# A change to a kernel

A Trainium2 kernel in raw Bass. Each change is traced through the code before it is run; then its result is given, and at the end why.

## The inputs

From the reference program:

~~~python
D_MODEL = 1024
BATCH = 1
SEQ = 256
DEPTH = 1
GRID_W = 64
CTX_LEN = 256
EPS = 1e-6
N_MOD = 6
D_HY = 512
HY_ORDER = 2
HY_BANDS = 16
HY_EMB = 1 + 2 * HY_BANDS
HY_FFN = 64
HY_DECAY_TARGET = 1e-2
HY_FAST_PCT = 0.3
HY_SLOW_PCT = 1.5
NA_HEADS = 8
HEAD_DIM = 64
D_NA = NA_HEADS * HEAD_DIM
WIN_ROWS = 8
WIN_COLS = 16
ROPE_THETA = 10000.0
NEG_INF = -1e30
PEER_HEADS = 8
PEER_N_KEYS = 128
PEER_N_EXPERTS = PEER_N_KEYS * PEER_N_KEYS
PEER_TOPK = 16
PEER_D_KEY = 256
PEER_D_HALF = PEER_D_KEY // 2
PEER_BLOCK = 128
COL_HY = 0
COL_Q = COL_HY + 3 * D_HY
COL_K = COL_Q + D_NA
COL_V = COL_K + D_NA
COL_G_HY = COL_V + D_NA
COL_G_NA = COL_G_HY + D_MODEL
N_PROJ = COL_G_NA + D_MODEL
DEPTH_2 = 2
N_HEADS = 8
HEAD_DIM_2 = 128
N_KV_HEADS = 2
Q_PER_KV = N_HEADS // N_KV_HEADS
ATTN_WIDTH = N_HEADS * HEAD_DIM_2
KV_WIDTH = N_KV_HEADS * HEAD_DIM_2
IDX_HEADS = 8
IDX_DIM = 64
TOPK_MAX = 256
Q_BLOCK = 128
ROPE_THETA_2 = 500000.0
ROPE_FRACTION = 4
SSD_EXPAND = 2
SSD_HEAD_DIM = 64
def setup_inputs(seed=0):
    out = dict(first_inputs(seed))
    for name, value in second_inputs(seed + 1).items():
        if name != "x":
            out[name + "_2"] = value
    return out
def setup_inputs(seed=0):
    import zlib
    import numpy as np
    out = dict(_drawn_inputs(seed))
    spreads = {}
    factors = {'q_norm_g': 5.428,
     'k_norm_g': 4.98,
     'na_rpb': 13.408,
     'ssd_conv_b_2': 4.934,
     'ssd_norm_w_2': 3.517,
     'ffn_conv_b_2': 5.364,
     'norm_final_w_2': 8.05,
     'hy_sin_freq': 3.373,
     'norm_ffn_w_2': 4.513}
    for name, (base, spread) in spreads.items():
        noise = np.random.default_rng([zlib.crc32(name.encode()), seed]).standard_normal(out[name].shape)
        drawn = base * np.exp(spread * noise) if base else spread * noise
        out[name] = jnp.asarray(drawn.astype(out[name].dtype))
    for name, factor in factors.items():
        out[name] = (out[name] * factor).astype(out[name].dtype)
    return out
~~~

## The kernel

This version passes the check below. Parts that the changes do not touch are left out, as marked.

~~~python
import math
from contextlib import ExitStack
import numpy as np
import concourse.bass as bass
from concourse import mybir
from concourse.alu_op_type import AluOpType as ALU
ACT = mybir.ActivationFunctionType
F32 = mybir.dt.float32
F32R = mybir.dt.float32r
I32 = mybir.dt.int32
U32 = mybir.dt.uint32
AX = mybir.AxisListType.X
P = 128
SEQ, D = 256, 1024
TT = SEQ // P
KD = D // P
# ... lines 17 to 19 left out
D_HY, NA_HEADS, HD = 512, 8, 64
# ... lines 21 to 24 left out
LAYERS, H2, HD2, KVH = 2, 8, 128, 2
# ... lines 26 to 29 left out
FFN = 2816
FT = FFN // P
# ... lines 32 to 76 left out
    L = SEQ
# ... lines 78 to 115 left out
def lay_out(i):
# ... lines 117 to 147 left out
    o["qk_g"] = np.concatenate([i["q_norm_g"][0], i["k_norm_g"][0]])[None]
# ... lines 149 to 178 left out
    o["w2_qkv"] = np.stack([chunked(pick(l, ("q", "ki")), 2, 512) for l in range(LAYERS)])
    o["w2_small"] = np.stack([chunked(pick(l, ("ki", "z"), ("dt", "ga")), 8, 104) for l in range(LAYERS)])
    o["w2_z"] = np.stack([chunked(pick(l, ("z", "xbc")), 2, 512) for l in range(LAYERS)])
    o["w2_xbc"] = np.stack([chunked(pick(l, ("xbc", "dt")), 8, P) for l in range(LAYERS)])
    o["w2_g"] = np.stack([chunked(pick(l, ("ga", "end")), 2, 512) for l in range(LAYERS)])
    o["w2_pa"] = np.stack([chunked(i["w_proj_attn_2"][l], 2, 512) for l in range(LAYERS)])
    o["w2_ps"] = np.stack([chunked(i["w_proj_ssd_2"][l], 2, 512) for l in range(LAYERS)])
    o["w2_o"] = np.stack([chunked(i["w_out_2"][l], 2, 512) for l in range(LAYERS)])
    up = i["ffn_w_up_2"].reshape(LAYERS, D, 2, FT // 2, 2 * P).transpose(0, 1, 3, 2, 4).reshape(LAYERS, D, 2 * FFN)
    o["w2_up"] = np.stack([chunked(up[l], 8, P) for l in range(LAYERS)])
    dn = i["ffn_w_down_2"]
    o["w2_dn"] = np.stack([chunked(dn[l], 1, D) for l in range(LAYERS)])
    return {k: np.ascontiguousarray(v) for k, v in o.items()}, {"consts": w_c, "hyc": w_h, "cols": w_v, "hyw": w_w}
NA_BANKS = {"gate": (0, 1), "nas": (2, 3, 4, 5), "nap": (6, 7), "nao": (6, 7)}
def psum_banks(order):
    bank, before, held, r = {}, {}, [0] * BANKS, 0
    for name, i in order:
        if name.endswith(".dn"):
# ... lines 197 to 202 stand in the diff
            r = 2 if name == "gate" else r
        else:
            b, r = r, (r + 1) % BANKS
        bank[(name, i)], before[(name, i)] = b, held[b]
        held[b] += 1
    return bank, before
def psum_order():
    g = []
    add = lambda name, n=1, first=0: g.extend((name, first + i) for i in range(n))
# ... lines 212 to 230 left out
    for h in range(1, NA_HEADS + 1):
# ... lines 232 to 238 left out
        g.append(("nao", h - 1))
    add("mix", 6, 2), add("mT", 4), add("gb", 2), add("mT", 4, 4), add("wout", 4)
# ... lines 241 to 249 left out
    add("acc", 2), add("L0.hTt", 4), add("acc", 2, 2), add("L0.hTt", 4, 4)
    for l in range(LAYERS):
        L = f"L{l}."
        if l:
            add(L + "hTt", 8)
# ... lines 255 to 267 left out
        for i in range(0, SSD_G * TT, 2):
            if i:
                g.extend([(L + "y", i - 1), (L + "yo", i - 1)])
            g.extend([(L + "gate", i), (L + "gate", i + 1), (L + "y", i)])
        i = SSD_G * TT
# ... lines 273 to 279 stand in the diff
FIRST_CHUNKS, CONTEXT_AT, SPECTRA_AT = 2, (3, 4, 5, 6), (7, 9)
def context_ks(m):
# ... lines 282 to 287 stand in the diff
LATE_AT = [4, 4, 5, 6, 9, 10, 12, 12]
def weight_order(turn):
    w = []
    def rows(name, out, n, groups, k_parts=4, l=None, first=0, split=True, width=CHUNK,
             last_by_tile=False):
        for j in range(n):
            a, b = groups(j)
            for k in range(k_parts):
                ends = k == k_parts - 1
                if last_by_tile and j == n - 1 and k == k_parts - 2:
                    w.append((name, l, first + j * k_parts + k, width, turn[(out, b)] + 1, False, split))
                    continue
                w.append((name, l, first + j * k_parts + k, width, turn[(out, b)] + 1 if ends else turn[(out, a)],
                          ends, split))
    def features(name, out, n, l=None):
        w.extend((name, l, j, CHUNK, turn[(out, j)] + 1, True, True) for j in range(n))
# ... lines 304 to 307 left out
    for h in range(1, NA_HEADS + 1):
        for k in range(2):
            kp, c = 2 * ((h - 1) % 2) + k, (h - 1) // 2
            done = turn[("nap", 2 * h - 2)] if kp < 2 else turn[("gate", 2 * c)] if kp == 2 else turn[("gate", 2 * c + 1)] + 1
            w.append(("w_in", None, 12 + 4 * c + kp, CHUNK, done, kp == 3, True))
        w.extend(("w_adaT", None, DOTS_PER_HEAD * (h - 1) + i, CHUNK, turn[("nao", h - 1)] + 1, True, False)
# ... lines 314 to 318 left out
    for n in reversed(range(LATE_DOTS)):
        w.insert(at + LATE_AT[n], ("w_adaT", None, ADA_DOTS - LATE_DOTS + n, CHUNK, turn[LATE_AFTER[n]] + 1, True, False))
    for m in range(16):
        w.append(("w_pq", None, m, CHUNK, turn[("pq", m)] + 1, True, True))
    for l in range(LAYERS):
        L = f"L{l}."
# ... lines 325 to 331 left out
        rows("w2_o", L + "wo", 2, two, l=l, last_by_tile=True)
        for c in range(FT // 2 + 1):
            if c < FT // 2:
                w.extend(("w2_up", l, 4 * c + m, CHUNK, turn[(L + "up", 4 * c + m)] + 1, True, True) for m in range(4))
            for k in range(2 * c - 2, 2 * c):
                if k >= 0:
                    last = k == FT - 1
                    done = ("dn", 3) if c == FT // 2 else ("up", 4 * c + 3)
                    w.append(("w2_dn", l, k, CHUNK, turn[(L + done[0], done[1])] + (last or c < FT // 2), last, True))
# ... lines 341 to 353 left out
def build(nc, d, where, out):
    ctx = ExitStack()
    sb = lambda n, cols, rows=P, dt=F32: ctx.enter_context(nc.sbuf_tensor(n, [rows, cols], dt))
    order = psum_order()
    turn = {g: n for n, g in enumerate(order)}
    assert len(turn) == len(order)
    bank_of, before_of = psum_banks(order)
    wplan = weight_order(turn)
# ... lines 362 to 368 stand in the diff
        pass
    w_hi = ctx.enter_context(nc.sbuf_tensor("w_hi", [P, SPLIT_RING, CHUNK], F32R))
    w_lo = ctx.enter_context(nc.sbuf_tensor("w_lo", [P, SPLIT_RING, CHUNK], F32R))
    a_parts = ctx.enter_context(nc.sbuf_tensor("a_parts", [P, 2, 2 * KD, SEQ], F32R))
    a_hi, a_lo = a_parts[:, 0], a_parts[:, 1]
    SPLIT_END = 2 * SPLIT_RING * CHUNK
    x = ctx.enter_context(nc.sbuf_tensor("x_rows", [P, TT, D], F32))
    n_c = sum(n for _, n in where["consts"].values())
    n_v = sum(n for _, n in where["cols"].values())
# ... lines 378 to 386 left out
    def V(name, j=0, n=1):
        a, _ = where["cols"][name]
        return cols[:, a + j:a + j + n]
# ... lines 390 to 423 left out
    def S(name):
        if name not in sems:
            sems[name] = ctx.enter_context(nc.semaphore(name))
        return sems[name]
    psum_filled = S("psum_filled")
    bank_read = [S(f"bank_read{b}") for b in range(BANKS)]
    weights_in = [S(f"weights_in{r}") for r in range(RING)]
    second_block = [w[0] for w in wplan].index("w2_qkv")
    weights_used = S("weights_used")
    hi_ready = S("weights_hi_ready")
    lo_ready = S("weights_lo_ready")
    lo_ready_v = S("weights_lo_ready_vector")
# ... lines 436 to 441 stand in the diff
        who, count = low_turn[n]
        return (lo_ready_v if who == "vector" else lo_ready), count
    dot_turn = {c: n for n, c in enumerate(c for c, w in enumerate(wplan) if w[0] == "w_adaT")}
    def used(c):
        if c in dot_turn:
            return S("ada_dots"), dot_turn[c] + 1
        return (psum_filled, wplan[c][4]) if wplan[c][5] else (weights_used, inner_turn[c] + 1)
    class SplitStream:
        def __init__(self, step):
            self.step, self.n = step, 0
        def before(self, n):
            while self.n < len(split_chunks):
# ... lines 454 to 457 left out
                if max(wplan[f][4] for f in freed) > n or (c >= second_block and n <= turn[("acc", 3)]):
# ... lines 459 to 466 left out
    chunk_at = {w[:3]: c for c, w in enumerate(wplan)}
    def weights_upto(eng, name, l, i):
        streams[id(eng)].upto(chunk_at[(name, l, i)])
    def due(eng, name, i):
        if id(eng) in streams:
            streams[id(eng)].before(turn[(name, i)])
    def bank(name, i):
        return psum[:, bank_of[(name, i)], :]
    def wait_filled(eng, name, i):
        due(eng, name, i)
        eng.wait_ge(psum_filled, turn[(name, i)] + 1)
    def read_value(name, i):
        return bank_read[bank_of[(name, i)]], before_of[(name, i)] + 1
    def wait_read(eng, name, i):
        due(eng, name, i)
        eng.wait_ge(*read_value(name, i))
    hyc_n = sum(n for _, n in where["hyc"].values())
    hyw_n = sum(n for _, n in where["hyw"].values())
    A_K = hyc_n
    A_G = A_K + 5120
# ... lines 487 to 502 left out
    A_FT = A_F + 4096
# ... lines 504 to 510 left out
    xs = area(A_FT + 2048, TT, D)
# ... lines 512 to 526 left out
    qk_g = area(A_G, 2 * HD)
# ... lines 528 to 647 left out
    def row_b(name, a, n):
        return d[name][0:1, a:a + n].to_broadcast([P, n])
# ... lines 650 to 656 left out
    def _(sp):
# ... lines 658 to 677 left out
    def _(pe):
        state = {"turn": 0, "chunk": 0}
        def open_(name, i, early=False):
            if not early:
                assert turn[(name, i)] == state["turn"], (name, i, order[state["turn"]])
                state["turn"] += 1
            if before_of[(name, i)]:
                pe.wait_ge(bank_read[bank_of[(name, i)]], before_of[(name, i)])
            return bank(name, i)
        def close(ins):
            ins.then_inc(psum_filled, 1)
        def take(name, l=None):
            while state["chunk"] in dot_turn:
                state["chunk"] += 1
            c = state["chunk"]
            assert wplan[c][:2] == (name, l), (wplan[c], name, l)
            state["chunk"] += 1
            if c not in split_turn:
                pe.wait_ge(weights_in[c % RING], 16 * (c // RING + 1))
                return wring[:, c % RING, :]
            n, width = split_turn[c], wplan[c][3]
            pe.wait_ge(*low_done(n))
            return w_hi[:, n % SPLIT_RING, 0:width], w_lo[:, n % SPLIT_RING, 0:width]
# ... lines 701 to 703 left out
        mm = lambda o, a, b, start, stop: nc.tensor.matmul(o, a, b, start=start, stop=stop, skip_group_check=True)
# ... lines 705 to 751 left out
        def feature_mm(name, l, out_, i, ready=None):
# ... lines 753 to 757 left out
        def feature_halves(name, l, out_, i, ready=None):
            w = take(name, l)
            o = open_(out_, i)
            for k in range(KD):
                if ready:
                    ready(k)
                mm(o.rearrange("p (a b) -> p a b", b=SEQ), w[0][:, k * P:(k + 1) * P], a_parts[:, :, k, :], k == 0, False)
                m = mm(o[:, 0:SEQ], w[1][:, k * P:(k + 1) * P], a_hi[:, k, :], False, k == KD - 1)
            close(m)
        def transposes(name, i, srcs):
            o = open_(name, i)
            for j, s in enumerate(srcs):
                n = s.shape[0]
                m = nc.tensor.transpose(o[0:s.shape[-1], j * n:(j + 1) * n], s, ident[0:n, 0:n])
            close(m)
        tile = lambda t: slice(t * P, (t + 1) * P)
        def tiles_turned(name, n):
            o = []
            for t in range(TT):
                for k in range(KD):
                    if not t:
                        o.append(open_(name, k))
                    if k % 4 == 0:
                        pe.wait_ge(S("tile_scaled"), 4 * n + 2 * t + k // 4 + 1)
                    m = nc.tensor.transpose(o[k][:, tile(t)], xs[:, t, tile(k)], ident)
                    if t:
                        close(m)
# ... lines 785 to 871 left out
        for m_ in range(FIRST_CHUNKS, 12):
# ... lines 873 to 978 left out
        wait_read(pe, "nao", NA_HEADS - 1)
        wait_read(pe, "nao", NA_HEADS - 2)
# ... lines 981 to 988 left out
        columns_of_rows("w_out", None, [("wout", 0), ("wout", 1)], [0, 0], early=True,
                        before=lambda: merged_turned("mT", merged, 1, 2), ready=lambda k: wait_read(pe, "mT", k))
# ... lines 991 to 1015 left out
                transposes(L + "hTt", 4 * t + q, [xs[:, t, tile(2 * q + j)] for j in range(2)])
        def first_columns(l, second_tile):
            L, ws = f"L{l}.", []
            o = open_(L + "qkv", 0, early=True)
            for kp in range(4):
# ... lines 1021 to 1023 left out
                wait_read(pe, L + "hTt", kp)
# ... lines 1025 to 1028 left out
            for kp in range(4):
                wait_read(pe, L + "hTt", 4 + kp)
# ... lines 1031 to 1053 left out
        for l in range(LAYERS):
            L = f"L{l}."
            if l:
                pe.wait_ge(S("tile_scaled"), 10)
                tile_turned(L, 0)
            def second_tile():
                pe.wait_ge(*((S("tile_scaled"), 12) if l else (S("scaled"), 3)))
# ... lines 1061 to 1122 left out
            def decay_sums():
                pe.wait_ge(S("adt_ready"), l + 1)
                o = open_(L + "acs", 0)
                for c in range(TT):
                    mm(o[:, 32 * c:32 * c + 32], upto, adt[:, 32 * c:32 * c + 32], c == 0, False)
                close(mm(o[:, 64:96], ones, adt[:, 0:32], False, True))
# ... lines 1129 to 1141 left out
            for c in range(TT):
                o = open_(L + "cb", c)
                for g in range(4):
                    m = mm(o[:, tile(g)], xbcT[:, 16 + g, tile(c)], xbcT[:, 20 + g, tile(c)], g == 0, g == 3)
                close(m)
            wait_read(pe, L + "Brow", 0)
            def states():
                pe.wait_ge(S("xdec_ready"), l + 1)
                for g in range(4):
                    close(mm(open_(L + "st", g), Brow[:, tile(g)], Xdec[:, 512 * g:512 * g + 512], True, True))
            def ssd_out(i):
                g, c = i // TT, i % TT
                pe.wait_ge(S("decay_ready"), 8 * l + i + 1)
                o = open_(L + "y", i)
                for h in range(HPG):
                    m = mm(o[:, SSD_P * h:SSD_P * (h + 1)], Lm[:, i % 2, tile(h)],
                           Xdt[:, c, 512 * g + SSD_P * h:512 * g + SSD_P * (h + 1)], h == 0, h == HPG - 1)
                close(m)
                if c:
                    wait_read(pe, L + "st", g)
                    close(mm(open_(L + "yo", i), xbcT[:, 20 + g, tile(c)], st[:, g, :], True, True))
            for i in range(0, SSD_G * TT, 2):
                columns_of_rows("w2_g", l, [(L + "gate", i), (L + "gate", i + 1)], [0, 0], early=True,
# ... lines 1165 to 1171 left out
            for m_ in range(16):
                pe.wait_ge(S("y_ready"), 4 * l + m_ // 4 + 1)
                transposes(L + "yT", m_, [X[:, t, tile(m_)] for t in range(TT)])
            columns_of_rows("w2_ps", l, [(L + "ps", 0), (L + "ps", 1)], [0, 0], 8,
                            ready=lambda k: wait_read(pe, L + "yT", k))
            columns_of_rows("w2_ps", l, [(L + "ps", 2), (L + "ps", 3)], [0, 0], 8, early=True,
                            before=lambda: merged_turned(L + "mT", merged2, 0, 3 + 2 * l))
            columns_of_rows("w2_o", l, [(L + "wo", 0), (L + "wo", 1)], [0, 0], early=True,
# ... lines 1180 to 1193 stand in the diff
                    for n in DOWN_ORDER:
                        for k, w in zip((FT - 2, FT - 1), last_two):
                            m = rows_mm(down[n], GLU_AT + k % GLU_RING, 1, n % 2, w, 512, False, k == FT - 1,
                                        at=512 * (n // 2))
                            if k == FT - 2 and n == 3:
                                m.then_inc(weights_used, 1)
                        close(m)
                    break
                for k in range(2 * c - 2, 2 * c) if c else ():
                    w = take("w2_dn", l)
# ... lines 1204 to 1208 left out
            state["turn"] += 4
    @block.scalar
    def _(act):
# ... lines 1212 to 1216 left out
        def weights_high(n, c):
# ... lines 1218 to 1222 left out
            width = wplan[c][3]
            a.reaches(A(w_hi[:, n % SPLIT_RING, 0:width], wring[:, c % RING, 0:width], ACT.Copy), hi_ready, n + 1)
        streams[id(act)] = SplitStream(weights_high)
        def read_high(name, i, out_, in_, **kw):
            wait_filled(act, name, i)
            a.reaches(A(out_, in_, ACT.Copy, **kw), S("read_high"), hi_turn[(name, i)] + 1)
        def read_out(name, i, out_, in_, func=ACT.Copy, **kw):
            wait_filled(act, name, i)
            a.reaches(A(out_, in_, func, **kw), *read_value(name, i))
        def norm_std(n, at, srcs, squares):
# ... lines 1233 to 1235 left out
            a.reaches(A(std[:, at:at + TT], ss[:, at:at + TT], ACT.Sqrt, scale=1.0 / D, bias=K("epscol")),
                     S("std_ready"), n + 1)
        def norm_tiles(n, halves, ready):
            a.done(A(lnw[:, 0:1], K("epscol"), ACT.Sqrt))
            summed = []
            for i in halves:
# ... lines 1242 to 1246 left out
                a.done(A(xs[:, t, half], x[:, t, half], ACT.Square, accum_out=part))
# ... lines 1248 to 1268 left out
        def ada_row_out(ch):
            if ch >= 2:
                act.wait_ge(psum_filled, turn[("adaT", ch - 2)] + 1)
            act.wait_ge(psum_filled, turn[("ada", ch)] + 1)
# ... lines 1273 to 1276 left out
        def spectrum_out(o_, parts):
            for i in parts:
                f, kind = i % 2, i // 2
                act.wait_ge(psum_filled, turn[("dftf", 4 * o_ + i)] + 1)
# ... lines 1281 to 1285 left out
        def spectrum_end(o_):
            act.wait_ge(psum_filled, turn[("nyq", o_)] + 1)
# ... lines 1288 to 1316 left out
        for m_ in range(12):
            wait_filled(act, "zhy", m_)
            a.reaches(A(zcT[:, m_, :], bank("zhy", m_)[:, 0:SEQ], ACT.Identity, bias=hy_bias[:, m_:m_ + 1],
                        scale=V("cw", 12 + m_)), S("hy_first_tap"), m_ + 1)
# ... lines 1321 to 1347 left out
        def na_turned(h):
            if h >= 1:
                wait_filled(act, "nao", h - 1)
# ... lines 1351 to 1359 left out
        for h in range(NA_HEADS + 1):
            if h < NA_HEADS:
                for t in range(TT):
                    due(act, "nas", 2 * h + t)
# ... lines 1364 to 1369 left out
                for t in range(TT):
                    i = 2 * h + t
                    act.wait_ge(S("na_inverse"), i + 1)
                    a.reaches(A(nap[h % 2][:, t, :], nap[h % 2][:, t, :], ACT.Copy, scale=ainv[:, i:i + 1]),
# ... lines 1374 to 1381 left out
        weights_upto(act, "w_hy_out", None, 3)
        gates_out((6, 7))
        weights_upto(act, "w_na_out", None, 3)
        weights_upto(act, "w_out", None, 2)
        for k in range(KD):
            if k == KD // 2:
                weights_upto(act, "w_out", None, 3)
            act.wait_ge(psum_filled, turn[("mT", k)] + 1)
            a.reaches(A(a_hi[:, k, :], bank("mT", k)[:, 0:SEQ], ACT.Copy), S("read_high"), hi_turn[("mT", k)] + 1)
        for n in range(2):
            read_out("gb", n, G[:, 0, 512 * n:512 * n + 512], bank("gb", n))
        def first_half(i):
            if i == 0:
                weights_upto(act, "w_out", None, 7)
            due(act, "wout", i)
# ... lines 1397 to 1399 left out
        weights_upto(act, "w_pq", None, SPLIT_RING - 1)
        for k in range(1, KD):
            act.wait_ge(S("modulated_lo"), 2 * KD + k + 1)
            a.reaches(A(modT[2][:, k, :], bank("hfT", k)[:, 0:SEQ], ACT.Copy), *read_value("hfT", k))
        for n in range(1, 4, 2):
            read_out("hfrow", n, xs[:, n // 2, 512 * (n % 2):512 * (n % 2) + 512], bank("hfrow", n))
        def key_scores_out(i):
            read_out("ps", i, scr[:, 4 * i:4 * i + 4, :], bank("ps", i).rearrange("p (a b) -> p a b", b=P))
        for q_ in range(4):
            for m_ in range(4, 8) if q_ == 1 else (4 * q_ + 1, 4 * q_ + 3):
                read_out("pq", m_, pqT[:, m_, :], bank("pq", m_)[:, 0:SEQ])
            key_scores_out(q_)
        for q_ in range(4, 8):
# ... lines 1413 to 1426 stand in the diff
        def pick_exp(g):
            act.wait_ge(S("peer_shifted"), g + 1)
            a.reaches(A(pexp[:, g, :], bests[:, g % 2, :], ACT.Exp, accum_out=psum_e[:, g:g + 1]), S("peer_exp"), g + 1)
        pick_exp(0)
        pick_exp(1)
        for q, (n0, n1) in enumerate(batches):
# ... lines 1433 to 1436 left out
            for n in range(n0, n1):
                if n >= 2 * BATCH:
                    act.wait_ge(S("pair_used"), n - 2 * BATCH + 1)
                a.reaches(A(diag[:, n % (2 * BATCH), :], ident, ACT.Copy, scale=pw[:, n % TOPK:n % TOPK + 1]),
# ... lines 1441 to 1443 left out
            if n1 == PICKS - 3:
                act.wait_ge(S("pair_used"), split_rows_freed(0))
                first_high(0, 0, range(4))
            if n1 == TOPK * (PEER_HEADS + 3):
                act.wait_ge(S("x_updated"), 2)
                a.done(A(xs[:, 0, :], x[:, 0, :], ACT.Square, accum_out=ss[:, 0:1]))
                a.settle()
                a.reaches(A(std[:, 0:1], ss[:, 0:1], ACT.Sqrt, scale=1.0 / D, bias=K("epscol")), S("first_std"), 1)
        weights_upto(act, "w2_qkv", 0, 0)
        a.done(A(lnw[:, 0:1], K("epscol"), ACT.Sqrt))
        def scaled_high(name, n, wcol):
            for k in range(n):
                read_high(name, k, a_hi[:, k, :], bank(name, k)[:, 0:SEQ], scale=V(wcol, k))
        for l in range(LAYERS):
            L = f"L{l}."
            if l == 0:
                weights_upto(act, "w2_qkv", 0, SPLIT_RING - 1)
                for half in range(2):
                    act.wait_ge(S("x_updated"), 3 + half)
                    hs = slice(512 * half, 512 * half + 512)
                    a.done(A(xs[:, 1, hs], x[:, 1, hs], ACT.Square, accum_out=ss[:, 1 + 2 * half:2 + 2 * half]))
                    a.settle()
                    if half == 0:
                        a.done(A(mean_half[:, 1:2], ss[:, 1:2], ACT.Identity, scale=1.0 / D, bias=K("epscol")))
                a.reaches(A(std[:, 1:2], ss[:, 3:4], ACT.Sqrt, scale=1.0 / D, bias=mean_half[:, 1:2]), S("std_ready"), 3)
            if l:
                first_high(l, 0, range(2, 4))
                weights_upto(act, "w2_qkv", l, SPLIT_RING - 1)
            first_high(l, 1, range(4))
# ... lines 1473 to 1550 left out
            for i in range(SSD_G * TT):
# ... lines 1552 to 1554 left out
                for half in range(2):
                    rows = dve_junk[:, 512 * half:512 * half + 512]
                    act.wait_ge(S(f"decay_rows_in{half}"), 16 * (8 * l + i + 1))
                    for j in range(4):
                        h = 32 * c + g * HPG + 4 * half + j
                        a.done(A(Lm[:, i % 2, (4 * half + j) * P:(4 * half + j + 1) * P], rows[:, j * P:(j + 1) * P],
                                 ACT.Relu, bias=acs_s[:, h:h + 1], scale=-1.0))
# ... lines 1562 to 1564 left out
                    if i:
                        ahead = 2 * i + 2 + half
                        weights_upto(act, *(("w2_g", l, ahead) if ahead < 16 else ("w2_pa", l, ahead - 16)))
                a.reaches(A(Lm[:, i % 2, :], Lm[:, i % 2, :], ACT.Exp, scale=-1.0), S("decay_exp"), 8 * l + i + 1)
# ... lines 1569 to 1573 left out
            weights_upto(act, "w2_pa", l, 4)
# ... lines 1575 to 1582 left out
            weights_upto(act, "w2_pa", l, 5)
            a.reaches(A(gstd, gsum, ACT.Sqrt, scale=1.0 / 512, bias=K("epscol")), S("gstd_ready"), l + 1)
            act.wait_ge(S("ginv_ready"), l + 1)
            for g in range(SSD_G):
                for t in range(TT):
                    xg = X[:, t, 512 * g:512 * g + 512]
                    ins = A(xg, xg, ACT.Copy, scale=ginv[:, 4 * t + g:4 * t + g + 1])
# ... lines 1590 to 1592 left out
                if g < 2:
                    weights_upto(act, "w2_pa", l, 6 + g)
            scaled_high(L + "yT", 16, f"snw{l}")
            for k in range(KD):
                if k % 4 == 0:
                    weights_upto(act, *(("w2_o", l, 4) if k else ("w2_ps", l, 14)))
                read_high(L + "mT", k, a_hi[:, k, :], bank(L + "mT", k)[:, 0:SEQ])
# ... lines 1600 to 1608 stand in the diff
                    act.wait_ge(S("glu_value"), FT * l + i + 1)
                    a.reaches(A(a_hi[:, GLU_AT + i % GLU_RING, :], conv_o[:, c % 2 * 4 + 2 + m_, :], ACT.Copy),
                              S("glu_high"), FT * l + i + 1)
            def up_half(n):
                wait_filled(act, L + "up", n)
                if n >= 4:
                    act.wait_ge(S("taps_done"), 2 * FT * l + n - 3)
                a.reaches(A(up_sum[:, n % 4, :], bank(L + "up", n)[:, SEQ:2 * SEQ], ACT.Copy), S("up_half"),
                          2 * FT * l + n + 1)
            for c in range(FT // 2):
                up_half(4 * c)
                for m_ in range(4):
# ... lines 1621 to 1626 left out
                    a.reaches(A(conv_o[:, c % 2 * 4 + m_, :], up_sum[:, n % 4, :], ACT.Identity,
                                bias=V(f"fcb{l}", col), scale=V(f"fcw{l}", 2 * 2 * FT + col)),
# ... lines 1629 to 1636 left out
            weights_upto(act, "w2_dn", l, FT - 1)
            glu_high(FT // 2 - 1)
            def down_read(i):
                if i == DOWN_ORDER[3] and l < LAYERS - 1:
                    weights_upto(act, "w2_qkv", l + 1, 2)
                    first_high(l + 1, 0, range(2))
# ... lines 1643 to 1645 left out
    def _(dve):
        v = Progress(dve, S("vector_steps"))
        T = nc.vector
        def weights_low(n, c):
# ... lines 1650 to 1652 left out
            width, r = wplan[c][3], n % SPLIT_RING
# ... lines 1654 to 1658 left out
        def readv(name, i, ins):
            v.reaches(ins, *read_value(name, i))
# ... lines 1661 to 1669 left out
        def tiles_scaled(n, tiles=range(TT)):
            for t in tiles:
                dve.wait_ge(S("tile_std"), 2 * n + t + 1)
                v.done(T.reciprocal(rinv[:, t:t + 1], std[:, t:t + 1]))
                v.settle()
                for half in range(2):
                    hs = slice(512 * half, 512 * half + 512)
                    v.reaches(T.tensor_scalar(xs[:, t, hs], x[:, t, hs], rinv[:, t:t + 1], None, ALU.mult),
                             S("tile_scaled"), 4 * n + 2 * t + half + 1)
# ... lines 1679 to 1713 left out
        def read_low(name, i, hi, lo, in_, scale=None):
            wait_filled(dve, name, i)
            dve.wait_ge(S("read_high"), hi_turn[(name, i)] + 1)
            if scale is None:
                ins = T.tensor_tensor(lo, in_, hi.bitcast(F32), ALU.subtract)
            else:
                ins = T.scalar_tensor_tensor(out=lo, in0=in_, scalar=scale, in1=hi.bitcast(F32), op0=ALU.mult,
# ... lines 1721 to 1794 left out
        def rotation_tables():
            dve.wait_ge(S("qk_g_in"), 16)
# ... lines 1797 to 1831 left out
        for m_ in range(12):
# ... lines 1833 to 1854 left out
        def gated_parts(at_, value, gate, sem, n):
# ... lines 1856 to 1858 left out
            v.reaches(T.tensor_tensor(a_lo[:, at_, :], value, a_hi[:, at_, :].bitcast(F32), ALU.subtract), sem, n)
# ... lines 1860 to 1997 left out
        early = ADA_DOTS - LATE_DOTS
# ... lines 1999 to 2008 left out
        for n in range(8):
# ... lines 2010 to 2015 left out
            else:
                readv("mix", n, T.tensor_tensor(sg, bank("mix", n), sg, ALU.mult))
                v.settle()
                ins = T.tensor_tensor(mg, mg, sg, ALU.add)
# ... lines 2020 to 2118 left out
        for _ in pick(0):
# ... lines 2120 to 2124 left out
        v.reaches(T.tensor_tensor(ada_col[:, late], ada_sum[:, late], V("b_ada", 40, LATE_DOTS), ALU.add),
                  S("ada_cols"), 2)
        for _ in pick(1):
            pass
        for g in range(heads_n):
            t = g // PEER_HEADS
            steps = pick(g + 2) if g + 2 < heads_n else iter(())
            for j in range(TOPK):
# ... lines 2133 to 2136 left out
                v.reaches(T.tensor_tensor_reduce(out=dot_junk[n % 2], in0=pair(n)[:, 0:D], in1=xs[:, t, :], scale=1.0,
# ... lines 2138 to 2153 left out
                if g == PEER_HEADS + 4 and j == TOPK - 1:
                    dve.wait_ge(S("first_std"), 1)
                    v.done(T.reciprocal(rinv[:, 0:1], std[:, 0:1]))
                    v.settle()
                    v.reaches(T.tensor_scalar(xs[:, 0, :], x[:, 0, :], rinv[:, 0:1], None, ALU.mult),
                             S("first_scaled"), 1)
            for _ in steps:
                pass
# ... lines 2162 to 2176 stand in the diff
                readv(name, i, ins)
        def rope2(view, heads_, r, c_, s_):
            xr = view[:, :, 0:2 * r]
            t1 = dve_junk[:, 0:heads_ * 2 * r].rearrange("p (h e) -> p h e", e=2 * r)
            t2 = dve_junk[:, 512:512 + heads_ * 2 * r].rearrange("p (h e) -> p h e", e=2 * r)
            tt(t1, xr, bc(c_, 1, [P, heads_, 2 * r]), ALU.mult)
# ... lines 2183 to 2188 left out
        def conv_in(name, i, o, wcol, bcol, taps, stride, col):
            wait_filled(dve, name, i)
            ps = bank(name, i)[:, 0:SEQ]
            ts(o, ps, V(wcol, stride * (taps - 1) + col), V(bcol, col), ALU.mult, ALU.add)
            for j in range(1, taps):
                v.settle()
                ins = T.scalar_tensor_tensor(out=o[:, j:SEQ], in0=ps[:, 0:SEQ - j],
                                             scalar=V(wcol, stride * (taps - 1 - j) + col), in1=o[:, j:SEQ],
# ... lines 2197 to 2201 left out
        for l in range(LAYERS):
            L = f"L{l}."
            if l == 0:
                weigh(len(batches) - 1)
                dve.wait_ge(S("pair_used"), split_rows_freed(2 * KD * SEQ))
                first_low(0, 0, range(4))
                peer_residual(1, lambda half: weights_upto(dve, "w2_qkv", 0, half))
# ... lines 2209 to 2211 left out
                v.reaches(T.tensor_scalar(xs[:, 1, :], x[:, 1, :], rinv[:, 1:2], None, ALU.mult), S("scaled"), 3)
            if l:
                first_low(l, 0, range(2, 4))
            first_low(l, 1, range(4))
# ... lines 2216 to 2239 left out
            def index_scores(t):
# ... lines 2241 to 2243 left out
                for h in range(IDX_HEADS):
# ... lines 2245 to 2248 left out
                    ins = T.scalar_tensor_tensor(out=sc, in0=bank(L + "is", b_)[:, at * n_keys:(at + 1) * n_keys],
# ... lines 2250 to 2395 left out
            for n in range(8):
                name, src, m_ = ("pa", 0, n) if n < 4 else ("ps", 1, n - 4)
                c, t = m_ // 2, m_ % 2
                if n == 4:
                    scaled_low(L + "yT", range(16), f"snw{l}")
# ... lines 2401 to 2405 left out
                else:
                    readv(L + name, m_, T.tensor_tensor(sg, bank(L + name, m_), sg, ALU.mult))
                    v.settle()
                    ins = T.tensor_tensor(mg, mg, sg, ALU.add)
                    if t:
                        v.reaches(ins, S("merged"), 3 + 2 * l + c)
                        for k in range(4 * c, 4 * c + 4):
                            read_low(L + "mT", k, a_hi[:, k, :], a_lo[:, k, :], bank(L + "mT", k)[:, 0:SEQ])
                    else:
                        v.done(ins)
            def residual(name, halves):
                for i in halves:
                    c, t = i // 2, i % 2
# ... lines 2419 to 2427 stand in the diff
                    at_, value = GLU_AT + i % GLU_RING, conv_o[:, c % 2 * 4 + 2 + m_, :]
                    dve.wait_ge(S("glu_high"), FT * l + i + 1)
                    v.reaches(T.tensor_tensor(a_lo[:, at_, :], value, a_hi[:, at_, :].bitcast(F32), ALU.subtract),
                              S("glu_ready"), FT * l + i + 1)
            def up_added(n):
                wait_filled(dve, L + "up", n)
                dve.wait_ge(S("up_half"), 2 * FT * l + n + 1)
                part = up_sum[:, n % 4, :]
                v.reaches(T.tensor_tensor(part, bank(L + "up", n)[:, 0:SEQ], part, ALU.add), *read_value(L + "up", n))
                v.settle()
                dve.sem_inc(S("up_summed"), 1)
            for c in range(FT // 2):
                up_added(4 * c)
                for m_ in range(4):
# ... lines 2442 to 2446 left out
                    for j in (1, 2):
                        ins = T.scalar_tensor_tensor(out=o[:, j:SEQ], in0=part[:, 0:SEQ - j],
                                                     scalar=V(f"fcw{l}", 2 * FT * (2 - j) + col), in1=o[:, j:SEQ],
# ... lines 2450 to 2466 left out
            residual(L + "dn", DOWN_ORDER[:3])
            if l < LAYERS - 1:
                tiles_scaled(2 + 2 * l, [0])
            residual(L + "dn", DOWN_ORDER[3:])
            if l < LAYERS - 1:
                first_low(l + 1, 0, range(2))
                tiles_scaled(2 + 2 * l, [1])
        dve.wait_ge(S("final_w_in"), 16)
        for t in range(TT):
            dve.wait_ge(S("tile_std"), 4 * LAYERS + t + 1)
            v.done(T.reciprocal(rinv[:, t:t + 1], std[:, t:t + 1]))
            v.settle()
            v.reaches(T.scalar_tensor_tensor(out=x[:, t, :], in0=x[:, t, :], scalar=rinv[:, t:t + 1], in1=final_w,
# ... lines 2480 to 2488 stand in the diff
            pool.wait_ge(hi_ready, n + 1)
            width, r = wplan[c][3], n % SPLIT_RING
            if c == chunk_at[("w_pq", None, 1)]:
                pool.wait_ge(S("modulated_lo"), 2 * KD + 1)
# ... lines 2493 to 2501 left out
        pool.dma_start(bias_qkv, row_b("b_in_row", 3 * D_HY, 1536)).then_inc(S("bias_qkv_in"), 16)
        wait_filled(pool, "spec", 7)
        pool.dma_start(namask, d["na_mask"]).then_inc(S("na_mask_in"), 16)
        for h in range(NA_HEADS):
            if h >= 2:
                due(pool, "nas", 2 * (h - 2) + 1)
                pool.wait_ge(S("na_max"), 2 * (h - 2) + 2)
            pool.dma_start(nabias[h % 2], d["rpb"][h]).then_inc(S(f"rpb_in{h % 2}"), 16)
            if h == 1:
# ... lines 2511 to 2513 left out
                pool.dma_start(dve_junk[:], row_b("c_row", 0, D)).then_inc(S("c_row_in"), 16)
                for part in range(2):
                    pool.dma_start(bias_gate[part], row_b("b_in_row", 3 * D_HY + 1536 + part * D, D)
                                   ).then_inc(S("bias_gate_in"), 16)
        wait_filled(pool, "mT", KD - 1)
# ... lines 2519 to 2521 left out
        weights_upto(pool, "w_pq", None, 11)
        for n in range(PICKS):
# ... lines 2524 to 2526 left out
            if n in (2, 4, 5, 6):
                weights_upto(pool, "w_pq", None, (12, 12, 13, 14, 15)[n - 2])
            if 4 <= n < 7:
                weights_upto(pool, "w_pq", None, ring_chunk(RING_PLACES[n - 4]) - last_query + 15)
# ... lines 2531 to 2543 left out
        for name, dst in (("dt_bias", dtb), ("a_log", alog), ("ssd_d", dskip)):
            pool.dma_start(dst, row_b(name, 0, 64)).then_inc(S("rows_in"), 16)
        wait_filled(pool, f"L{LAYERS - 1}.mT", KD - 1)
        pool.dma_start(final_w, row_b("final_w", 0, D)).then_inc(S("final_w_in"), 16)
# ... lines 2548 to 2560 left out
~~~

## The check

Each version is built for the chip and then run in the instruction-level simulator with its race detector on. The run must end, and the outputs must be finite and agree with the reference within bounds. A version can fail by a data race, a semaphore race, a deadlock, NaN or inf, wrong values, a read of memory that it has not written, or a refusal by the build. The simulator fills memory that was never written with NaN and refuses most reads of bytes that still belong to an earlier tile.

## Change 1, to the kernel above

~~~diff
--- before.py
+++ after.py
@@ -197,6 +197,8 @@
             b = 4 + i
         elif name.endswith(".up"):
             b = i % 4
+        elif name.endswith(".fTt"):
+            b = 4 + i % 4
         elif name in NA_BANKS:
             banks_ = NA_BANKS[name]
             b = banks_[i % len(banks_)]
@@ -273,7 +275,7 @@
         g.extend([(L + "y", i - 1), (L + "yo", i - 1)])
         add(L + "pa", 4), add(L + "yT", 16), add(L + "ps", 2), add(L + "mT", 4), add(L + "ps", 2, 2)
         add(L + "mT", 4, 4), add(L + "wo", 4)
-        add(L + "fT", KD), add(L + "up", 2 * FT)
+        add(L + "fTt", 8), add(L + "up", 2 * FT)
         g.extend((L + "dn", i) for i in DOWN_ORDER)
     return g
 TURN_AFTER, TURNED, SILU_BEHIND = 8, 15, 3
@@ -282,6 +284,7 @@
     j = 2 * CONTEXT_AT.index(m)
     return range(j, j + 2)
 DOWN_ORDER = (0, 2, 1, 3)
+BY_TILE = 2
 FILTER_ORDER = [4 * t + 2 * o + j for o in range(2) for j in range(2) for t in range(TT)]
 ADA_FIRST, ADA_DOTS, DOTS_PER_HEAD, LATE_DOTS = 4, 32, 3, 8
 LATE_AFTER = [("nao", NA_HEADS - 1)] * 4 + [("mix", 3)] * 2 + [("mT", 3)] * 2
@@ -362,7 +365,7 @@
     split_chunks = [c for c, w in enumerate(wplan) if w[6]]
     split_turn = {c: n for n, c in enumerate(split_chunks)}
     inner_turn = {c: n for n, c in enumerate(c for c, w in enumerate(wplan) if not w[5])}
-    SPLIT_OUT = ("nao", "mT") + tuple(f"L{l}.{n}" for l in range(LAYERS) for n in ("hTt", "o", "yT", "mT", "fT"))
+    SPLIT_OUT = ("nao", "mT") + tuple(f"L{l}.{n}" for l in range(LAYERS) for n in ("hTt", "o", "yT", "mT", "fTt"))
     hi_turn = {g: n for n, g in enumerate(g for g in order if g[0] in SPLIT_OUT)}
     wring = ctx.enter_context(nc.sbuf_tensor("wring", [P, RING, CHUNK], F32))
     with nc.sbuf_tensor("pair_rows", [P, 4 * SPLIT_RING * CHUNK], F32) as pair_rows:
@@ -436,6 +439,7 @@
     low_turn, low_counts = {}, {"pool": 0, "vector": 0}
     for n_, c_ in enumerate(split_chunks):
         who = "vector" if wplan[c_][0] in ("w2_up", "w2_dn") or 0 <= c_ - second_block < 2 else "pool"
+        who = "pool" if wplan[c_][0] == "w2_up" and wplan[c_][2] == 2 else who
         low_counts[who] += 1
         low_turn[n_] = (who, low_counts[who])
     def low_done(n):
@@ -1180,14 +1184,31 @@
                             before=lambda: merged_turned(L + "mT", merged2, 1, 4 + 2 * l),
                             ready=lambda k: wait_read(pe, L + "mT", k))
             columns_of_rows("w2_o", l, [(L + "wo", 2), (L + "wo", 3)], [0, 0], last_by_tile=True)
-            tiles_turned(L + "fT", 1 + 2 * l)
+            def rows_turned(t):
+                for q in range(4):
+                    pe.wait_ge(S("tile_scaled"), 4 * (1 + 2 * l) + 2 * t + q // 2 + 1)
+                    transposes(L + "fTt", 4 * t + q, [xs[:, t, tile(2 * q + j)] for j in range(2)])
+            rows_turned(0)
+            ups = [take("w2_up", l) for _ in range(BY_TILE)]
+            up_out = [open_(L + "up", m_, early=True) for m_ in range(BY_TILE)]
+            for t in range(TT):
+                if t:
+                    rows_turned(1)
+                for k in range(KD):
+                    wait_read(pe, L + "fTt", 4 * t + k // 2)
+                    for w, o in zip(ups, up_out):
+                        both = o.rearrange("p (a b) -> p a b", b=SEQ)[:, :, tile(t)]
+                        mm(both, w[0][:, k * P:(k + 1) * P], a_parts[:, :, k, tile(t)], k == 0, False)
+                        m = mm(o[:, tile(t)], w[1][:, k * P:(k + 1) * P], a_hi[:, k, tile(t)], False, k == KD - 1)
+                        if t and k == KD - 1:
+                            close(m)
+            state["turn"] += BY_TILE
             for c in range(FT // 2 + 1):
                 if c == 1:
                     down = [open_(L + "dn", n, early=True) for n in range(4)]
                 if c < FT // 2:
-                    for m_ in range(4):
-                        feature_halves("w2_up", l, L + "up", 4 * c + m_,
-                                       None if 4 * c + m_ else lambda k: wait_read(pe, L + "fT", k))
+                    for m_ in range(0 if c else BY_TILE, 4):
+                        feature_halves("w2_up", l, L + "up", 4 * c + m_)
                 if c == FT // 2:
                     pe.wait_ge(S("glu_ready"), FT * l + FT)
                     last_two = [take("w2_dn", l), take("w2_dn", l)]
@@ -1413,14 +1434,14 @@
             key_scores_out(q_)
         for n in range(2):
             read_out("gb2", n, G[:, 1, 512 * n:512 * n + 512], bank("gb2", n))
-        def first_high(l, t, quarters_):
+        def first_high(l, t, quarters_, out_="hTt", wcol="mixw"):
             for q in quarters_:
-                name, i = f"L{l}.hTt", 4 * t + q
+                name, i = f"L{l}.{out_}", 4 * t + q
                 act.wait_ge(psum_filled, turn[(name, i)] + 1)
                 for j in range(2):
                     k = 2 * q + j
                     ins = A(a_hi[:, k, t * P:(t + 1) * P], bank(name, i)[:, j * P:(j + 1) * P], ACT.Copy,
-                            scale=V(f"mixw{l}", k))
+                            scale=V(f"{wcol}{l}", k))
                     if j == 0:
                         a.done(ins)
                 a.reaches(ins, S("read_high"), hi_turn[(name, i)] + 1)
@@ -1600,9 +1621,12 @@
             def half_read(i):
                 if i == 0:
                     weights_upto(act, "w2_o", l, 7)
-                wait_read(act, L + "wo", i)
+                if i == 3:
+                    weights_upto(act, "w2_up", l, 2)
+                act.wait_ge(*read_value(L + "wo", i))
             norm_tiles(1 + 2 * l, range(4), half_read)
-            scaled_high(L + "fT", KD, f"ffnw{l}")
+            for t in range(TT):
+                first_high(l, t, range(4), "fTt", "ffnw")
             def glu_high(c):
                 for m_ in range(2):
                     i = 2 * c + m_
@@ -2162,15 +2186,17 @@
         def scaled_low(name, ks, wcol):
             for k in ks:
                 read_low(name, k, a_hi[:, k, :], a_lo[:, k, :], bank(name, k)[:, 0:SEQ], V(wcol, k))
-        def first_low(l, t, quarters_):
+        def first_low(l, t, quarters_, out_="hTt", wcol="mixw"):
             for q in quarters_:
-                name, i = f"L{l}.hTt", 4 * t + q
-                wait_filled(dve, name, i)
+                name, i = f"L{l}.{out_}", 4 * t + q
+                if out_ == "hTt":
+                    due(dve, name, i)
+                dve.wait_ge(psum_filled, turn[(name, i)] + 1)
                 dve.wait_ge(S("read_high"), hi_turn[(name, i)] + 1)
                 for j in range(2):
                     k, ts_ = 2 * q + j, slice(t * P, (t + 1) * P)
                     ins = T.scalar_tensor_tensor(out=a_lo[:, k, ts_], in0=bank(name, i)[:, j * P:(j + 1) * P],
-                                                 scalar=V(f"mixw{l}", k), in1=a_hi[:, k, ts_].bitcast(F32),
+                                                 scalar=V(f"{wcol}{l}", k), in1=a_hi[:, k, ts_].bitcast(F32),
                                                  op0=ALU.mult, op1=ALU.subtract)
                     if j == 0:
                         v.done(ins)
@@ -2419,9 +2445,12 @@
                     wait_filled(dve, name, i)
                     xv = x[:, t, 512 * c:512 * c + 512]
                     readv(name, i, T.tensor_tensor(xv, xv, bank(name, i), ALU.add))
-            residual(L + "wo", range(4))
-            tiles_scaled(1 + 2 * l)
-            scaled_low(L + "fT", range(KD), f"ffnw{l}")
+            residual(L + "wo", range(3))
+            tiles_scaled(1 + 2 * l, [0])
+            residual(L + "wo", [3])
+            tiles_scaled(1 + 2 * l, [1])
+            for t in range(TT):
+                first_low(l, t, range(4), "fTt", "ffnw")
             def glu_parts(c):
                 for m_ in range(2):
                     i = 2 * c + m_
@@ -2480,9 +2509,9 @@
                                             op0=ALU.mult, op1=ALU.mult), S("out_ready"), t + 1)
     @block.gpsimd
     def _(pool):
+        pool.dma_start(qk_g, row_b("qk_g", 0, 2 * HD)).then_inc(S("qk_g_in"), 16)
         pool.wait_ge(psum_filled, turn[("ada", 1)] + 1)
         pool.dma_start(xc, d["ctx"].rearrange("p (a b) -> p a b", b=D)).then_inc(S("ctx_in"), 16)
-        pool.dma_start(qk_g, row_b("qk_g", 0, 2 * HD)).then_inc(S("qk_g_in"), 16)
         def weights_low(n, c):
             if low_turn[n][0] != "pool":
                 return
~~~

### Trace

1. Hunks, in order.
 - `psum_banks`: `.fTt` goes to bank `4 + i % 4`.
 - `psum_order`: `fT` (8) becomes `fTt` (8).
 - `BY_TILE = 2`.
 - `SPLIT_OUT` is renamed, so `hi_turn` has `fTt` keys.
 - The low split of `w2_up` chunk 2 moves from vector to pool.
 - Tensor queue: transposes by tile, with `up` 0 and 1 opened early and accumulated over both tiles.
 - `first_high` and `first_low` gain `out_` and `wcol`; `first_low` skips `due` for `fTt`.
 - `half_read`: `wait_read` becomes a plain `wait_ge`, and `weights_upto("w2_up", l, 2)` runs at i = 3.
 - Vector residual and scaling split as wo 0..2, tile 0, wo 3, tile 1.
 - Pool: the `qk_g` DMA moves ahead of the `ada` wait.

2. Banks. fTt 0..3 take banks 4..7, and fTt 4..7 take them again. `up` 0 and 1 take banks 0 and 1, still open while fTt 4..7 are transposed. No bank is shared, so the open groups keep their bits. `open_` waits for `before_of` reads of each bank. The order list and `state["turn"]` agree: fTt 0..7 advance it by 8, then `state["turn"] += BY_TILE` covers up 0 and 1, both closed in that order after fTt 7. Closes.

3. Accumulation flags in `up`. For tile 0, k = 0, `mm(both, ..., k == 0, False)` starts with two strips: columns 0..127 and 256..383. For tile 1, k = 0, start is set again on the same bank. The Trainium skill's PSUM page says that a start clears the bits of the whole 2 KiB bank, not its data. Does that lose tile 0? Its columns are finished by then: the last low-weight product of tile 0 is at k = 7, before t = 1. The tile 1 matmuls write columns 128..255 and 384..511 only. Tile 0's data stays. Closes.

4. Operands. The `both` view is [128, 2, 128], and `a_parts[:, :, k, tile(t)]` is [128, 2, 128], 256 columns in one bank. The low product takes 128 columns into `o[:, tile(t)]`. The `up_half` reads of columns 256..511 and 0..255 find both halves written. Legal and complete.

5. Hi and low parts. `first_high` writes `a_hi[:, k, t*P:(t+1)*P]` for k = 2q, 2q+1, with `ffnw{l}` as scale, and posts `read_high` at `hi_turn + 1`. `first_low` waits for that, writes `a_lo` and posts the bank read. The tensor queue waits `wait_read(pe, L + "fTt", 4 * t + k // 2)`: k = 0 → 0, k = 7 → 3, tile 1 k = 7 → 7. Each a_parts read is therefore behind both writes. Closes.

6. Scaled counts. For l = 0, n = 1, tile 0 posts 5, 6 and tile 1 posts 7, 8. `4*(1+2*l) + 2*t + q//2 + 1` gives 5, 5, 6, 6, then 7, 7, 8, 8. For l = 1 the values are 13..16. Closes. Residual i = 0, 2 are the halves of tile 0, so both are added before its scaling. Whether `norm_tiles` posts `tile_std` for tile 0 after i = 2 stands in lines left out; the verdict does not rest on that.

7. The removed `due` in `half_read`. Old: `wait_read(act, L + "wo", i)` called `due` at each i, so scalar split there the weights that were due. New: `act.wait_ge(*read_value(L + "wo", i))` splits nothing. Scalar's explicit splits are `weights_upto(act, "w2_o", l, 7)` at i = 0 and `weights_upto(act, "w2_up", l, 2)` at i = 3. Between them, the hi part of `w2_up` 0 is not issued.

8. Does vector demand that hi part earlier? `residual(L + "wo", range(3))` still uses `wait_filled(dve, name, i)`, which calls `due`, hence `before(turn[wo i])`. The test is `if max(wplan[f][4] for f in freed) > n`. `rows("w2_o", L + "wo", 2, two, ..., last_by_tile=True)` gives, for the second pair (wo 2, wo 3):
 - o4 and o5 carry `turn[(wo, 2)]`;
 - o6 and o7 carry `turn[(wo, 3)] + 1`.

9. Which of these does up0 reuse? `w_hi[:, n % SPLIT_RING]` says split chunk n - SPLIT_RING. The value of SPLIT_RING is left out. With 2, up2 would wait for up0's own use and scalar's `weights_upto("w2_up", l, 2)` could not finish, so it is at least 3. With 3, up0 follows o5; with 4, o4; with more, a chunk no later than o3, whose turn is at most `turn[wo 1] + 1`. In all cases the bound is not greater than `turn[wo 2]`, so `before(turn[wo 2])` goes on to split up0. The construction of `freed` is in lines 454 to 457, left out.

10. Who does the low part of up0? `low_turn` names vector for `w2_up`; only index 2 is moved to pool. The body of vector's `weights_low` is left out in part, but the low part is weight minus hi, and pool's twin has `pool.wait_ge(hi_ready, n + 1)`. Vector must wait for hi of up0, inside `due`, before the wait and the read of wo 2.

11. The cycle:
 - Vector at wo 2 waits for `hi_ready` of up0.
 - Scalar at `half_read(2)` waits for the bank read of wo 2, which vector posts through `readv` after that wait.
 - Scalar's hi of up0 stands behind it, at `half_read(3)`.
 Could another queue post hi of up0? `hi_ready` is incremented by `weights_high` on scalar alone in the printed lines. In the old code `due(act, "wo", 2)` made the same hi splits before scalar's wait, which broke the cycle. For `dn` the comparable place is harmless, since the next layer's `w2_qkv` low parts are pool's and vector's step posts nothing.

12. The skipped `due` in `first_low` for `fTt`: otherwise up3's low part would be demanded before scalar's hi. The skip removes that one; the residual keeps its `due`.

13. `qk_g` moved first: 128 columns at A_G are now written before `ada` 1 is done. Earlier users of A_G are in lines left out. `rotation_tables` still waits `qk_g_in` for 16. Nothing printed shows a conflict.

14. Weighing. Arithmetic, banks and counts hold. The stop at wo 2 of layer 0 follows from the printed predicates on every schedule, subject to the hidden construction of `freed`. The possible early `qk_g` conflict rests on unseen lines. The forecast is a deadlock between vector and scalar at wo 2.

Verdict before the run: it deadlocks (chance of passing: 42 in 100).

### Result

The version deadlocked.

~~~text
DeadlockException: Deadlock detected!
simulate(): machine quiescent with 30 timeline(s) still parked — deadlock:
  core 0 I-12933: parked on SemWait { wait: SyncWait { sync_type: semaphore, id: 101, ant_name: Some("bank_read0"), wait_mode: sem_ge_imm, wait_value: Some(45), wait_reg: None }, receive_overhead_ns: 8 }
  core 0 I-18178: parked on SemWait { wait: SyncWait { sync_type: semaphore, id: 116, ant_name: Some("weights_hi_ready"), wait_mode: sem_ge_imm, wait_value: Some(178), wait_reg: None }, receive_overhead_ns: 7 }
[cut]
~~~

## Trying a fix

Steps 7 to 11 found this fault. `weights_hi_ready` at 178 is likely vector's wait for `w2_up` 0, and `bank_read0` at 45 scalar's wait in `half_read`; the message is cut. The repair restores scalar's `due` before that wait, leaving the tile split intact.

~~~diff
--- before.py
+++ after.py
@@ -1624,5 +1624,5 @@
                 if i == 3:
                     weights_upto(act, "w2_up", l, 2)
-                act.wait_ge(*read_value(L + "wo", i))
+                wait_read(act, L + "wo", i)
             norm_tiles(1 + 2 * l, range(4), half_read)
             for t in range(TT):
~~~

Scalar again posts the high parts that vector's `due` can demand at each `wo` turn before it waits for vector's read. The tensor queue can fill `wo` 2 and 3 without that read. At i = 3 the explicit split through `w2_up` 2 stays, and the following `due` should find nothing more. Left-out stream lines, pool's later split in layer 1 and the early `qk_g` DMA could still hide a second fault, but the printed waits favour a pass. Chance of passing: 82 in 100.

The patched version passed the check.

The pass confirms that restoring scalar's `due` at each `wo` read removes the deadlock in the simulator; the patched version was not run on a chip. It does not show which `wo` turn or chunk was stuck; the try guessed at the chunk and relied on the trace for the turn. The patch cures the fault. It gives up the bare wait, so scalar's due splits again come before its wait. The tile split and the early `qk_g` transfer stay, neither tested alone.

## Why change 1 failed

The rule: an engine has to issue what another engine needs for posting a count before it waits for that count. It follows from each engine issuing its instructions in program order: what stands behind a wait is not issued until the wait passes. It bears on this change because `wait_read` and `wait_filled` both run `due` before their wait. Before the change, both engines ran `due` at each `wo` turn, so scalar's high parts came first. The hang page of the Trainium skill gives an unsatisfiable set of waits as a cause of hangs, so a chip would likely hang too (not run).

The trace in hindsight. Steps 7 to 11 decided it, and the restored line bears them out. Step 14's "The stop at wo 2 of layer 0 follows" is firmer than the print allows: by step 9's own bound a ring of six or more puts `w2_up` 0 behind `w2_o` 2 or an earlier chunk, so vector could stop at an earlier `wo`; SPLIT_RING is left out, and the message does not place the wait. Step 4 gives both reads to `up_half`, but that reads columns 256..511 only; columns 0..255 are read by vector's `up_added`, and the conclusion stands. Steps 8 to 10 rested on left-out lines (`two`, `freed`, vector's `weights_low`), and step 12 on an assumed ring size. The patched version keeps the early `qk_g` transfer of step 13 and the tile split of steps 2 to 6, so those doubts are settled for the simulator only.

To carry over. Where a wait helper also issues prefetch work, check before replacing it by a bare wait which instructions it would have issued, and whether another engine needs them before it can post the count that is waited for.
